# Two-layer decoder step with top-k attention, retention and MLPs

A Trainium2 kernel in Tile, and a series of changes to it. Each change is traced through the code, then its result is given.

The kernel runs one decoder step on 512 prompt tokens and 32 sample tokens, held transposed in eight `xT` tiles, through attention, a first MLP, retention and a second MLP. `run` streams weight blocks, splits the weights into high and low float32r parts, as `take_x` and `split_into` do for the activations, and accumulates three products per `k` in a two-bank `mm` tile. Each finished tile is handed to an evacuation, which waits in `held` while `finish_norm` still has to write the row scales `RB`; generators in `follow` and `side` interleave the remaining work between matmuls. SBUF tiles come from tagged pools such as `hs` and `xs` with 16 slots each. Tile derives the semaphores from the data dependencies and gives a slot on once the last reader of its tile is done.

## The inputs

The reference program's inputs, by name, type and shape:

~~~text
x_prompt: float32 [1, 512, 1024]
x_sample: float32 [8, 4, 1024]
cache_k: float32 [1, 40, 128, 2, 128]
cache_v: float32 [1, 40, 128, 2, 128]
cache_kidx: float32 [1, 40, 128, 64]
state_ret: float32 [1, 8, 4, 256, 512]
page_table: int32 [8, 4]
rel_bias: float32 [32, 8]
ln_mix: float32 [2, 1024]
ln_mlp: float32 [2, 1024]
att_w_in: float32 [1, 1024, 1860]
att_q_gain: float32 [1, 128]
att_k_gain: float32 [1, 128]
att_w_out: float32 [1, 1024, 1024]
ret_w_in: float32 [1, 1024, 6144]
ret_w_out: float32 [1, 2048, 1024]
mlp_w_in: float32 [2, 1024, 4096]
mlp_w_out: float32 [2, 4096, 1024]
~~~

## The kernel

This version passes the check below. Parts that the changes do not touch are left out, as marked.

~~~python
import math
from contextlib import ExitStack
import numpy as np
import concourse.bass as bass
import concourse.tile as tile
from concourse import mybir
from concourse._compat import with_exitstack
from concourse.masks import make_identity
import concourse._compat as _compat
def _warn_once_fixed(msg, *args, **kwargs):
    kwargs.pop("level", None)
_compat.warn_once_per_call_stack = _warn_once_fixed
_compat.log.warn_once_per_call_stack = _warn_once_fixed
try:
    import concourse.bass as _b
    _b.log.warn_once_per_call_stack = _warn_once_fixed
except Exception:
    pass
FT = mybir.dt.float32
FR = mybir.dt.float32r
BF = mybir.dt.bfloat16
I32 = mybir.dt.int32
AF = mybir.ActivationFunctionType
OP = mybir.AluOpType
D = 1024
KT = 8
SP = 512
NB = 8
TS = 4
NS = NB * TS
T = SP + NS
HALF = T // 2
TP = 640
NPG = 4
PG = 128
DFF = 4096
EPS = 1e-6
NEG = -1e30
CAUSAL = -3.0e38
TAKEN = -3.4e38
PRESENT = -3.2e38
DUMMY = 3.3e38
TOPK = 128
TOPK_S = 129
HEADS = 8
KVH = 2
RH = 4
NBK = 643
BLK_OFF = (0, 128, 384, 768)
_CA = {}
def _layout():
    off = 0
    for name, n in (("kdec", 16), ("kdecs", 4), ("bmask", 8), ("himask", 4), ("wselm", 64),
                    ("newmask", 64), ("seldup", 128), ("ei", 256), ("el", 256), ("s01", 32),
                    ("sneg", 32), ("atts", 128)):
        _CA[name] = (off, off + n)
        off += n
    return off
NCA = _layout()
def shape_constants():
    c = np.zeros((128, NCA), np.float32)
    def put(name, a):
        a = np.asarray(a, np.float64)
        lo, hi = _CA[name]
        c[:a.shape[0], lo:hi] = a.reshape(a.shape[0], -1)
# ... lines 66 to 74 left out
    hi, ti, real = w // 4, w % 4, w < 16
    put("himask", (hi[:, None] == np.arange(4)[None, :]) & real[:, None])
    bt = np.arange(32)
    bb, tt = bt // 4, bt % 4
    g = np.arange(2)
    same_i = (bb[None, None, :] == (4 * g[None, :, None] + q[:, None, None])) & \
             (tt[None, None, :] == ti[:, None, None]) & real[:, None, None]
    put("wselm", same_i)
    put("newmask", np.where(bb[None, None, :] == 4 * g[None, :, None] + q[:, None, None], 0.0, NEG))
    sd = np.zeros((68, 128))
    sd[np.arange(64), np.arange(64)] = 1
    sd[np.arange(64), 64 + np.arange(64)] = 1
    put("seldup", sd)
    put("ei", same_i.transpose(2, 1, 0))
    same_l = (bb[None, None, :] == (4 * g[None, :, None] + q[:, None, None])) & \
# ... lines 90 to 99 left out
    pos = np.concatenate([np.arange(SP), np.tile(SP + np.arange(TS), NB)]).astype(np.float32)
# ... lines 101 to 117 left out
def decoder_step(ctx, tc, x_prompt, x_sample, cache_k, cache_v, cache_kidx, state_ret, page_table,
# ... lines 119 to 123 left out
    V, A, G, PE, SY = nc.vector, nc.scalar, nc.gpsimd, nc.tensor, nc.sync
    base = ctx.enter_context(tc.tile_pool(name="base", bufs=1))
    wp = ctx.enter_context(tc.tile_pool(name="wp", bufs=2))
    hsp = ctx.enter_context(tc.tile_pool(name="hsp", bufs=16))
    xsp = ctx.enter_context(tc.tile_pool(name="xsp", bufs=16))
    tmp = ctx.enter_context(tc.tile_pool(name="tmp", bufs=2))
    dram = ctx.enter_context(tc.tile_pool(name="dram", bufs=1, space=bass.MemoryType.DRAM))
    PS = {}
    def open_psum(st, name, mm, a, b):
        pool = st.enter_context(tc.tile_pool(name=name, bufs=1, space=bass.MemoryType.PSUM))
        PS.update(pool=pool, mm=mm, a=a, b=b)
    def ps_mm():
        return PS["pool"].tile([128, 2, 512], FT, name="mm", tag="mm", bufs=PS["mm"])
    def ps_a():
        return PS["pool"].tile([128, 512], FT, name="pa", tag="pa", bufs=PS["a"])
    def ps_b():
        return PS["pool"].tile([128, 512], FT, name="pb", tag="pb", bufs=PS["b"])
    def raw_tile():
        return wp.tile([128, 2048], FT, name="raw", tag="raw", bufs=3)
    def hs_tile(dt=FR):
        return hsp.tile([128, T], dt, name="hs", tag="hs")
    def xs_tile(dt=FR):
        return xsp.tile([128, T], dt, name="xs", tag="xs")
    def halves(ps, rows=slice(0, 128)):
        return ps[rows, :, :HALF]
    def two(ap):
        return ap.rearrange("p (c n) -> p c n", c=2)
    follow, side, held = [], [], []
    norm = {"pending": False}
    def advance(gens, amount):
        while gens and amount > 0:
            try:
                amount -= next(gens[0])
            except StopIteration:
                gens.pop(0)
        return min(amount, 0.0) if gens else 0.0
    def finish(evac, i, ps):
        g = evac(i, ps)
        if g is not None:
            next(g)
            follow.append(g)
    def release():
        while held and not norm["pending"]:
            finish(*held.pop(0))
    def tick():
        for g in list(follow):
            try:
                next(g)
            except StopIteration:
                follow.remove(g)
        release()
        for s in side:
            s[2] = advance(s[0], s[2] + s[1])
    def settle():
        while follow or held:
            release()
            for g in list(follow):
                try:
                    next(g)
                except StopIteration:
                    follow.remove(g)
    def drain(first, *others):
        live = [first, *others]
        spent = [0.0] * len(live)
        while first:
            i = min((n for n in range(len(live)) if live[n]), key=lambda n: spent[n])
            try:
                spent[i] += next(live[i][0])
            except StopIteration:
                live[i].pop(0)
    xin, xin_s = [], []
    for c in range(4):
        xin.append([hs_tile(FT)[:, :512].rearrange("p (b d) -> p b d", b=2) for _ in range(2)])
        for i in range(2):
            (A if i else SY).dma_start(xin[c][i], x_prompt[0, 256 * i:256 * (i + 1), 256 * c:256 * (c + 1)]
# ... lines 199 to 202 left out
    grow = base.tile([34, 128], FT, name="grow")
# ... lines 204 to 207 left out
    ident = base.tile([128, 128], FT, name="ident")
    make_identity(nc, ident)
    ones = base.tile([128, 128], FT, name="ones")
    G.memset(ones, 1.0)
    xT = [base.tile([128, T], FT, name=f"x{k}") for k in range(KT)]
    XS = [None] * KT
    acc = base.tile([128, TP], FT, name="acc")
    G.memset(acc, 0.0)
    sqp = base.tile([128, TP], FT, name="sqp")
    G.memset(sqp, 0.0)
    gains = base.tile([128, 34], FT, name="gains")
    RB = base.tile([128, T], FT, name="RB")
    v1 = base.tile([128, 8], FT, name="v1")
    ca = base.tile([128, NCA], FT, name="ca")
    ptab = base.tile([1, NB * NPG], I32, name="ptab")
    def cst(name, rows=128):
        lo, hi = _CA[name]
        return ca[:rows, lo:hi]
    def rsqrt(x, n):
        h = tmp.tile([128, 20], I32, name="rsh")
        V.tensor_scalar(h[:, :n], x.bitcast(I32), 1, None, op0=OP.logical_shift_right)
        yi = tmp.tile([128, 20], I32, name="rsi")
        V.tensor_scalar(yi[:, :n], h[:, :n], -1.0, 1597463007.0, op0=OP.mult, op1=OP.add)
        y = yi[:, :n].bitcast(FT)
        a = tmp.tile([128, 20], FT, name="rsa")
        b = tmp.tile([128, 20], FT, name="rsb")
        out = tmp.tile([128, 20], FT, name="rso")
        for _ in range(3):
            V.tensor_tensor(a[:, :n], y, y, op=OP.mult)
            V.scalar_tensor_tensor(b[:, :n], a[:, :n], -0.5, x, op0=OP.mult, op1=OP.mult)
            V.scalar_tensor_tensor(out[:, :n], b[:, :n], 1.5, y, op0=OP.add, op1=OP.mult)
            y = out[:, :n]
        return out
    def token_sums(src):
        ps = ps_b()
        for b in range(5):
            PE.matmul(ps[:, b:b + 1], src[:, 128 * b:128 * (b + 1)], ones[:, 0:1], start=True, stop=True)
        return ps
    def diagonals(r):
        dg = tmp.tile([128, 4, 128], FT, name="dg", bufs=1)
        ds = tmp.tile([NS, NS], FT, name="ds")
        for b in range(4):
            V.tensor_scalar(dg[:, b, :], ident, r[:, b:b + 1], None, op0=OP.mult)
        V.tensor_scalar(ds, ident[:NS, :NS], r[:NS, 4:5], None, op0=OP.mult)
        return dg, ds
    def spread(dgs):
        dg, ds = dgs
        pa, pb = ps_a(), ps_b()
        PE.matmul(pa, ones, dg.rearrange("p b n -> p (b n)"), start=True, stop=True)
        PE.matmul(pb[:, :NS], ones[:NS, :], ds, start=True, stop=True)
        return pa, pb[:, :NS]
    def finish_norm(then=None):
        yield
        ps = token_sums(acc)
        V.tensor_scalar(v1[:, :5], ps[:, :5], 1.0 / D, EPS, op0=OP.mult, op1=OP.add)
        dgs = diagonals(rsqrt(v1[:, :5], 5))
        yield
        yield
        yield
        a, b = spread(dgs)
        A.activation(RB[:, :512], a, AF.Copy)
        V.tensor_copy(RB[:, 512:], b)
        if then:
            then()
        norm["pending"] = False
    def start_norm(then=None):
        norm["pending"] = True
        follow.append(finish_norm(then))
    def take_x(k, gi):
        xh, xl = XS[k] = (xs_tile(), xs_tile())
        g = gains[:, gi * 8 + k:gi * 8 + k + 1]
        A.activation(xh, xT[k], AF.Identity, scale=g)
        V.scalar_tensor_tensor(xl, xT[k], g, xh.bitcast(FT), op0=OP.mult, op1=OP.subtract)
        sq = tmp.tile([128, T], FT, name="sq")
        A.activation(sq, xT[k], AF.Square)
        if k == 0:
            G.tensor_copy(acc[:, :T], sq)
        else:
            G.tensor_tensor(acc[:, :T], sq, acc[:, :T], op=OP.add)
    def split_w(view, eng):
        nk, cols = view.shape[1], view.shape[2]
        wh = wp.tile([128, 1024], FR, name="wh", tag="wh", bufs=2)
        wl = wp.tile([128, 1024], FR, name="wl", tag="wl", bufs=2)
        h = wh[:, :nk * cols].rearrange("p (k c) -> p k c", k=nk)
        l = wl[:, :nk * cols].rearrange("p (k c) -> p k c", k=nk)
        A.activation(h, view, AF.Copy)
        eng.tensor_tensor(l, view, h.bitcast(FT), op=OP.subtract)
        return h, l
    def block(src, k0, nk, c0, cols, xs, evac, m=128, eng=None):
        raw = {}
        def view():
            if "v" not in raw:
                t = raw_tile()
                raw["v"] = t[:, :nk * cols].rearrange("p (k c) -> p k c", k=nk)
                SY.dma_start(raw["v"], src[128 * k0:128 * (k0 + nk), c0:c0 + cols]
                             .rearrange("(k p) c -> p k c", p=128))
            return raw["v"]
# ... lines 305 to 310 left out
    def run(units):
        hl = None
        for i, u in enumerate(units):
            if hl is None:
                hl = u["split"]()
            nxt = units[i + 1]["split"]() if i + 1 < len(units) else None
            if i + 2 < len(units):
                units[i + 2]["load"]()
            m = u["m"]
            for t in range(u["tiles"]):
                xs = u["xs"]() if callable(u["xs"]) else u["xs"]
                ps = ps_mm()
                n = len(xs)
                for k in range(n):
                    xh, xl = xs[k]
                    for w, xx in ((hl[0], (xh, xl)), (hl[1], (xh,))):
                        for x in xx:
                            for c in range(2):
                                PE.matmul(ps[:m, c, :HALF], w[:, k, m * t:m * (t + 1)], x[:, HALF * c:HALF * (c + 1)],
                                          start=(k == 0 and w is hl[0] and x is xh),
                                          stop=(k == n - 1 and w is hl[1]))
                    if k % 2:
                        if k == n - 1:
                            held.append((u["evac"], u["first"] + t, ps))
                            release()
                        tick()
            hl = nxt
    def dense8(src, c0, cols, evac, m=128, eng=None):
        return block(src, 0, 8, c0, cols, XS, evac, m, eng)
    def dense4(src, k0, xs, evac, eng=None):
        return block(src, k0, 4, 0, 512, xs, evac, eng=eng) + \
            block(src, k0, 4, 512, 512, xs, lambda m, ps: evac(m + 4, ps), eng=eng)
    def add_to_x(done=None):
        def evac(m, ps):
            V.tensor_tensor(two(xT[m]), halves(ps), two(xT[m]), op=OP.add)
            if done:
                return done(m)
        return evac
    def split_into(dst_h, dst_l, src):
        A.activation(dst_h, src, AF.Copy)
        V.tensor_tensor(dst_l, src, dst_h.bitcast(FT), op=OP.subtract)
    with ExitStack() as st:
        ap = st.enter_context(tc.tile_pool(name="att", bufs=1))
# ... lines 354 to 358 left out
        for k in range(KT):
            ps = ps_mm()
            for b in range(4):
                src = xin[k // 2][b // 2][:, b % 2, 128 * (k % 2):128 * (k % 2 + 1)]
                PE.transpose(ps[:, 0, 128 * b:128 * (b + 1)], src, ident)
            PE.transpose(ps[:, 1, :NS], xin_s[k // 4][:, 128 * (k % 4):128 * (k % 4 + 1)], ident[:NS, :NS])
            V.tensor_copy(xT[k][:, :SP], ps[:, 0, :])
            V.tensor_copy(xT[k][:, SP:], ps[:, 1, :NS])
            take_x(k, 0)
        SY.dma_start(ca, c_all)
        SY.dma_start(ptab, page_table.rearrange("b n -> (b n)").rearrange("(o n) -> o n", o=1))
        start_norm()
        brow_d = dram.tile([HEADS, 128, NBK], FT, name="brow_d")
        def make_bias():
            rb = ap.tile([32, HEADS], FT, name="rb")
            SY.dma_start(rb, rel_bias)
            for c, (lo, hi) in enumerate(((0, 512), (512, NBK))):
                n = hi - lo
                oh = raw_tile()[:32, :1024].rearrange("p (a n) -> p a n", a=2)
                SY.dma_start(oh[:, :, :n], c_bkt[:, :, lo:hi])
                yield 0.1
                pbk = ps_a()
                PE.matmul(pbk[:8, :n], rb, oh[:, 0, :n], start=True, stop=True)
                brow = ap.tile([8, 512], FT, name="brow", tag="KT", bufs=6)
                V.tensor_tensor(brow[:, :n], pbk[:8, :n], oh[:8, 1, :n], op=OP.add)
                SY.dma_start(brow_d[:, :, lo:hi], brow[:, None, :n].to_broadcast([HEADS, 128, n]))
                yield 0.5
        qiT = [hs_tile(FT) for _ in range(2)]
        kw = hs_tile(FT)[:68]
        kiT = hs_tile(FT)
        kitok = ap.tile([128, 5, 68], FT, name="kitok")
        SC, ready = {}, set()
        nmask = ap.tile([128, 1152], BF, name="nmask")
        qis = [ap.tile([128, 2, 4, 32], FT, name=f"qis{it}") for it in range(2)]
        for t in qis:
            G.memset(t, 0.0)
        def ev_qi(i, ps):
            V.tensor_tensor(two(qiT[i]), halves(ps), two(RB), op=OP.mult)
            for s in range(2):
                hi = 2 * i + s
                G.tensor_copy(qis[i][64 * s:64 * s + 64, :, :, 4 * hi:4 * hi + 4],
                              qiT[i][64 * s:64 * s + 64, SP:].rearrange("p (g j t) -> p g j t", g=2, j=4))
        def ev_kw(i, ps):
            V.tensor_tensor(two(kw), halves(ps, slice(0, 68)), two(RB[:68]), op=OP.mult)
            yield
            for c, (lo, hi) in enumerate(((0, 512), (512, T))):
                ps = ps_a()
                PE.matmul(ps[:, :hi - lo], cst("seldup", 68), kw[:, lo:hi], start=True, stop=True)
                A.activation(kiT[:, lo:hi], ps[:, :hi - lo], AF.Copy)
            ps = ps_b()
            for b in range(5):
                n = 128 if b < 4 else NS
                PE.transpose(ps[:n, 68 * b:68 * (b + 1)], kw[:, 128 * b:128 * b + n], ident[:68, :68])
            A.activation(kitok[:, :4, :], ps[:, :272].rearrange("p (b d) -> p b d", b=4), AF.Copy)
            A.activation(kitok[:NS, 4, :], ps[:NS, 272:340], AF.Copy)
            SY.dma_start(kidx_prompt[0, 0].rearrange("(b p) d -> p b d", p=128), kitok[:, :4, :64])
            SY.dma_start(kidx_sample[0].rearrange("b t d -> (b t) d"), kitok[:NS, 4, :64])
            side.append([deferred, 1.0, 0.0])
            side.append([picks, 1.0, 0.0])
        def scores(blk):
            W = 128 * (blk + 1)
            sc = SC[blk] = ap.tile([128, 512], FT, name="sc", tag="KT", bufs=6)[:, :W]
# ... lines 421 to 436 left out
        m8 = ap.tile([128, 8], FT, name="m8")
        def select(blk):
            W = 128 * (blk + 1)
# ... lines 440 to 449 left out
        wsel = ap.tile([128, 2, NS], FT, name="wsel")
        pages = []
        kid = {}
        ss = ap.tile([NS, T + 8], FT, name="ss")
        nsel = ap.tile([NS, T], BF, name="nsel")
        el = ap.tile([NS, 2, 128], BF, name="el")
        def load_kidx():
            kid["t"] = raw_tile().rearrange("p (b n d) -> p b n d", b=NB, n=NPG)
            for j in range(NB * NPG):
                r = SY.value_load(ptab[0:1, j:j + 1], min_val=0, max_val=cache_k.shape[1] - 1)
                pages.append(r)
                SY.dma_start(kid["t"][:, j // NPG, j % NPG, :],
                             cache_kidx[0][bass.ds(r, 1)].rearrange("o s d -> (o s) d"))
                if j % 4 == 3:
                    yield 0.5
        def sample_scores():
            for gr in range(2):
                ps = ps_b()
                PE.matmul(ps[:, :4], ei[:, gr, :], kitok[:NS, 4, 64:68], start=True, stop=True)
                wj = tmp.tile([128, 4], FT, name="wj")
                wc = tmp.tile([128, 1], FT, name="wc")
                V.scalar_tensor_tensor(wj, ps[:, :4], 1.0, cst("himask"), op0=OP.mult, op1=OP.mult, accum_out=wc)
                V.tensor_scalar(wsel[:, gr, :], cst("wselm").rearrange("p (g r) -> p g r", g=2)[:, gr, :],
                                wc, None, op0=OP.mult)
            V.tensor_copy(el, cst("el", NS).rearrange("p (g r) -> p g r", g=2))
            rls = []
            for gr in range(2):
                kis = []
                for j in range(4):
                    b = 4 * gr + j
                    kd = hs_tile(FT)[:, :512].rearrange("p (n a d) -> p n a d", n=NPG, a=2)
                    G.tensor_copy(kd, kid["t"][:, b, :, None, :].to_broadcast([128, NPG, 2, 64]))
                    ps = ps_b()
                    for n in range(NPG):
                        PE.transpose(ps[:, 128 * n:128 * (n + 1)], kd[:, n].rearrange("p a d -> p (a d)"), ident)
                    t = hs_tile(FT)[:, :512]
                    A.activation(t, ps, AF.Copy)
                    kis.append(t)
                    yield 0.4
                pi = ps_mm()
                for it in range(2):
                    for c, (lo, hi) in enumerate(((0, HALF), (HALF, SP))):
                        for j in range(4):
                            PE.matmul(pi[32 * j:32 * (j + 1), c, :hi - lo], qis[it][:, gr, j, :], kis[j][:, lo:hi],
                                      start=(it == 0), stop=False, skip_group_check=True, tile_position=(0, 32 * j))
                for it in range(2):
                    PE.matmul(pi[:, 1, SP - HALF:HALF], qis[it][:, gr].rearrange("p j r -> p (j r)"), kiT[:, SP:],
                              start=False, stop=(it == 1), skip_group_check=True)
                rl = hs_tile(FT)
                A.activation(two(rl), halves(pi), AF.Relu)
                rls.append(rl)
                yield 2.0
            pscore = ps_mm()
            for gr in range(2):
                for c in range(2):
                    PE.matmul(pscore[:NS, c, :HALF], wsel[:, gr, :], rls[gr][:, HALF * c:HALF * (c + 1)],
                              start=(gr == 0), stop=(gr == 1))
            V.tensor_copy(ss[:, :HALF], pscore[:NS, 0, :HALF])
            V.tensor_copy(ss[:, HALF:SP], pscore[:NS, 1, :SP - HALF])
            V.tensor_tensor(ss[:, SP:T], pscore[:NS, 1, SP - HALF:HALF], cst("s01", NS), op=OP.mult)
            V.tensor_tensor(ss[:, SP:T], ss[:, SP:T], cst("sneg", NS), op=OP.add)
            V.memset(ss[:, T:], DUMMY)
            ready.add("sample")
            yield 1.8
        s8 = ap.tile([NS, 8], FT, name="s8")
# ... lines 515 to 526 left out
        kT = [ap.tile([128, T], FT, name=f"kT{g}") for g in range(KVH)]
        ve = ap.tile([128, 5], FT, name="ve")
        vtok = ap.tile([128, 5, 256], FT, name="vtok")
        def head_norm(ps, gain, out):
            z = hs_tile(FT)
            A.activation(two(z), halves(ps), AF.Copy)
            A.activation(sqp[:, :T], z, AF.Square)
            yield
            s = token_sums(sqp)
            vv = tmp.tile([128, 8], FT, name="vv")
            V.scalar_tensor_tensor(vv[:, :5], s[:, :5], 1.0 / 128, ve[:, :5], op0=OP.mult, op1=OP.add)
            dgs = diagonals(rsqrt(vv[:, :5], 5))
            yield
            yield
            yield
            yield
            a, b = spread(dgs)
            V.scalar_tensor_tensor(out[:, :SP], z[:, :SP], gain, a, op0=OP.mult, op1=OP.mult)
            V.scalar_tensor_tensor(out[:, SP:], z[:, SP:], gain, b, op0=OP.mult, op1=OP.mult)
        def to_tokens(src, dst):
            pa, pb = ps_a(), ps_b()
            for b in range(4):
                PE.transpose(pa[:, 128 * b:128 * (b + 1)], src[:, 128 * b:128 * (b + 1)], ident)
            PE.transpose(pb[:NS, :128], src[:, SP:], ident)
            A.activation(dst[:, :4, :], pa.rearrange("p (b d) -> p b d", b=4), AF.Copy)
            A.activation(dst[:NS, 4, :], pb[:NS, :128], AF.Copy)
        def ev_k(g, ps):
            if g == 0:
                V.tensor_scalar(ve, v1[:, :5], EPS, None, op0=OP.mult)
            yield from head_norm(ps, gains[:, 33:34], kT[g])
            yield
            ktok = ap.tile([128, 5, 128], FT, name="ktok", tag="ktok")
            to_tokens(kT[g], ktok)
            SY.dma_start(k_prompt[0, 0, :, g, :].rearrange("(b p) d -> p b d", p=128), ktok[:, :4, :])
            SY.dma_start(k_sample[0, :, :, g, :].rearrange("b t d -> (b t) d"), ktok[:NS, 4, :])
        def ev_v(g, ps):
            z = hs_tile(FT)
            V.tensor_tensor(two(z), halves(ps), two(RB), op=OP.mult)
            yield
            to_tokens(z, vtok[:, :, 128 * g:128 * (g + 1)])
            if g:
                SY.dma_start(v_prompt[0, 0].rearrange("(b p) g d -> p b (g d)", p=128), vtok[:, :4, :])
                SY.dma_start(v_sample[0].rearrange("b t g d -> (b t) (g d)"), vtok[:NS, 4, :])
        gq = ap.tile([128, 1], FT, name="gq")
        V.tensor_scalar(gq, gains[:, 32:33], 128.0 ** -0.5, None, op0=OP.mult)
        Qs = []
        for g in range(KVH):
            t = ap.tile([128, 2, 4, HEADS, TS], FT, name=f"Qs{g}")
# ... lines 575 to 577 left out
        qv = ap.tile([128, 8, 5], FT, name="qv")
        QR = [None] * 2
        def ev_q(h, ps):
# ... lines 581 to 587 left out
            if h % 4 == 3:
                g = h // 4
                r = ap.tile([128, 4, 5], FT, name=f"qr{g}")
# ... lines 591 to 593 left out
                dq = ap.tile([NS, 4, NS], FT, name="dq")
# ... lines 595 to 605 left out
        OS = {}
        def prompt_heads(hs):
            H = {}
            def masks(h):
                s = H[h] = {}
                s["strip"] = ap.tile([128, 512], FT, name="strip", bufs=2)
                SY.dma_start(s["strip"], bass.AP(tensor=brow_d.tensor, offset=brow_d.offset + h * 128 * NBK + 131,
                                                 ap=[[NBK - 1, 128], [1, 512]]))
                P = ap.tile([128, 1280], FT, name="P", bufs=3)
# ... lines 615 to 620 left out
            def softmax(h):
                s = H[h]
                mx = tmp.tile([128, 4], FT, name="mx")
                sm = tmp.tile([128, 4], FT, name="sm")
                for blk in range(4):
                    W = 128 * (blk + 1)
                    ps = ps_a()
                    PE.matmul(ps[:, :W], qT[h][:, 128 * blk:128 * (blk + 1)], kT[h // 4][:, :W], start=True, stop=True)
                    lg = ap.tile([128, W], FT, name="lg", tag="KT", bufs=6)
# ... lines 630 to 640 left out
            def values(h):
                s = H[h]
                PT = []
                for j in range(4):
# ... lines 645 to 649 left out
                    t = ap.tile([128, n], FT, name=f"PT{j}", tag="KT", bufs=6)
                    if j % 2:
                        V.tensor_copy(t, ps[:, :n])
                    else:
                        A.activation(t, ps[:, :n], AF.Copy)
                    PT.append(t)
                    yield 0.06 * (4 - j)
                po = ps_a()
                for j in range(4):
                    PE.matmul(po[:, 128 * j:], vtok[:, j, 128 * (h // 4):128 * (h // 4 + 1)], PT[j],
                              start=(j == 0), stop=(j == 3))
                    yield 0.22 * (4 - j)
                oh_, ol_ = (xs_tile(), xs_tile()) if h in (2, 3) else (hs_tile(), hs_tile())
                OS[h] = (oh_, ol_)
                split_into(oh_[:, :SP], ol_[:, :SP], po)
            n = len(hs)
            for h in hs[:2]:
# ... lines 667 to 674 left out
        bs = ap.tile([128, 516], FT, name="bs", tag="ktok")
        def load_bs():
            for j in range(4):
                for h in range(HEADS):
                    SY.dma_start(bs[32 * j + 4 * h:32 * j + 4 * h + 4, :],
                                 bass.AP(tensor=brow_d.tensor, offset=brow_d.offset + h * 128 * NBK + 3,
                                         ap=[[NBK - 1, 4], [1, 516]]))
        def gather(cache, b0):
            t = raw_tile().rearrange("p (b n d) -> p b n d", b=2, n=NPG)
            for i in range(2 * NPG):
                SY.dma_start(t[:, i // NPG, i % NPG, :],
                             cache[0][bass.ds(pages[NPG * b0 + i], 1)].rearrange("o s g d -> (o s) (g d)"))
            return t
        osT = ap.tile([128, HEADS, NB, TS], FT, name="osT")
        def sample_group(gr):
            K = [gather(cache_k, 4 * gr), gather(cache_k, 4 * gr + 2)]
            Ps = ap.tile([128, T], FT, name="Ps")
# ... lines 692 to 694 left out
            nb = tmp.tile([128, NS], FT, name="nb")
# ... lines 696 to 703 left out
            for g in range(KVH):
                kts = []
                for j in range(4):
                    ps = ps_b()
                    for n in range(NPG):
                        PE.transpose(ps[:, 128 * n:128 * (n + 1)], K[j // 2][:, j % 2, n, 128 * g:128 * (g + 1)], ident)
                    t = xs_tile(FT)[:, :512]
                    if j % 2:
                        V.tensor_copy(t, ps)
                    else:
                        A.activation(t, ps, AF.Copy)
                    kts.append(t)
                    yield 0.3
                for c, (lo, hi) in enumerate(((0, HALF), (HALF, SP))):
                    for j in range(4):
                        PE.matmul(pl[32 * j:32 * (j + 1), c, :hi - lo],
# ... lines 720 to 725 left out
            mx = tmp.tile([128, 1], FT, name="mxs")
            sm = tmp.tile([128, 1], FT, name="sms")
# ... lines 728 to 732 left out
            V.tensor_scalar(Ps, Ps, sm, None, op0=OP.mult)
            Vc = [gather(cache_v, 4 * gr), gather(cache_v, 4 * gr + 2)]
            for _ in range(4):
                yield 1.0
            pt, pn = ps_b(), ps_b()
            for n in range(NPG):
                PE.transpose(pt[:, 128 * n:128 * (n + 1)], Ps[:, 128 * n:128 * (n + 1)], ident)
            PE.transpose(pn[:NS, :128], Ps[:, SP:], ident)
            PTs = xs_tile(FT)
            A.activation(PTs[:, :SP], pt, AF.Copy)
            PTn = ap.tile([NS, 128], FT, name="PTn")
            V.tensor_copy(PTn, pn[:NS, :128])
            yield 1.0
            po = ps_b()
            for n in range(NPG):
                for j in range(4):
                    PE.matmul(po[32 * j:32 * (j + 1), :256], PTs[:, 128 * n + 32 * j:128 * n + 32 * (j + 1)],
                              Vc[j // 2][:, j % 2, n, :], start=(n == 0), stop=False,
                              skip_group_check=True, tile_position=(0, 32 * j))
            PE.matmul(po[:, :256], PTn, vtok[:NS, 4, :], start=False, stop=True, skip_group_check=True)
            ot = ap.tile([128, 256], FT, name="ot")
# ... lines 754 to 763 left out
        def sample_into(h):
            s = osT[:, h].rearrange("p b t -> p (b t)")
            split_into(OS[h][0][:, SP:], OS[h][1][:, SP:], s)
# ... lines 767 to 769 left out
        def queries(g):
            units = []
            for c in range(2):
                units += dense8(w_in, 512 * g + 256 * c, 256, lambda i, ps, c=c: ev_q(4 * g + 2 * c + i, ps), eng=G)
            return units
        run(dense8(w_in, 1536, 256, ev_qi) + dense8(w_in, 1792, 68, ev_kw, m=68)
            + dense8(w_in, 1024, 256, ev_k, eng=G) + dense8(w_in, 1280, 256, ev_v, eng=G) + queries(0))
        settle()
        side.clear()
        drain(deferred, picks)
        drain(picks)
        load_bs()
        side.append([heads[:1], 1.6, 0.0])
        run(queries(1))
        settle()
        heads[:1] = side.pop()[0]
        drain([sample_group(0), sample_group(1)], heads)
        for h in range(4):
            sample_into(h)
        side.append([heads, 1.6, 0.0])
        run(dense4(att_w_out[0], 0, lambda: [OS[i] for i in range(4)], add_to_x()))
        settle()
        side.clear()
        drain(heads)
        for h in range(4, 8):
            sample_into(h)
        run(dense4(att_w_out[0], 4, lambda: [OS[4 + i] for i in range(4)], add_to_x(lambda m: take_x(m, 2))))
    def mlp(l, done):
        with ExitStack() as st:
            mp = st.enter_context(tc.tile_pool(name=f"mlp{l}", bufs=2))
            open_psum(st, f"mlp_ps{l}", 3, 1, 1)
            start_norm()
            H = {}
            def up(c):
                H[c] = []
                def ev(i, ps):
                    r = mp.tile([128, T], FT, name="r")
                    V.scalar_tensor_tensor(two(r), halves(ps), 0.0, two(RB), op0=OP.max, op1=OP.mult)
                    A.activation(r, r, AF.Square)
                    hh, hl = hs_tile(), hs_tile()
                    split_into(hh, hl, r)
                    H[c].append((hh, hl))
                return dense8(mlp_w_in[l], 512 * c, 256, ev) + dense8(mlp_w_in[l], 512 * c + 256, 256, ev)
# ... lines 813 to 821 left out
    with ExitStack() as st:
        rp = st.enter_context(tc.tile_pool(name="ret", bufs=1))
        open_psum(st, "ret_ps", 2, 2, 2)
        w_in = ret_w_in[0]
        rot = rp.tile([128, 2, T], FT, name="rot")
        SY.dma_start(rot, c_rot)
        def scale_rot():
            for i in range(2):
                V.tensor_tensor(rot[:, i, :], rot[:, i, :], RB, op=OP.mult)
        start_norm(scale_rot)
        gam4 = [float(np.exp(np.log1p(-np.exp2(-5.0 - h)) * 4.0)) for h in range(RH)]
        qarr = []
        atsr = []
        for i in range(2):
            t = rp.tile([128, 2, 2, 4, 32], FT, name=f"qarr{i}")
            G.memset(t, 0.0)
            qarr.append(t)
            t = rp.tile([NS, 4, 32], FT, name=f"atsr{i}")
            G.memset(t, 0.0)
            atsr.append(t)
        ST = {}
        def rotated(c0, name, s, key, after):
            def ev(i, ps):
                cos, sin = two(rot[:, 0, :]), two(rot[:, 1, :])
                if i == 0:
                    out = s[key] = [rp.tile([128, T], FT, name=f"{name}{j}", bufs=1) for j in range(2)]
                    V.tensor_tensor(two(out[0]), halves(ps), cos, op=OP.mult)
                    V.tensor_tensor(two(out[1]), halves(ps), sin, op=OP.mult)
                    yield
                else:
                    out = s[key]
                    b_ = rp.tile([128, T], FT, name="rotb", tag="tz", bufs=3)
                    V.tensor_tensor(two(b_), halves(ps), sin, op=OP.mult)
                    G.tensor_tensor(out[0], out[0], b_, op=OP.subtract)
                    c_ = rp.tile([128, T], FT, name="rotc", tag="tz", bufs=3)
                    V.tensor_tensor(two(c_), halves(ps), cos, op=OP.mult)
                    G.tensor_tensor(out[1], out[1], c_, op=OP.add)
                    yield
                    yield
                    yield
                    yield from after()
            return dense8(w_in, c0, 256, ev)
        def project(h):
            s = ST[h] = {"v": [], "vf": None, "g": []}
            def after_k():
                kr = s["k"]
                kd = s["kd"] = rp.tile([128, 4, 256], FT, name="ktd")
# ... lines 869 to 879 left out
                krep = rp.tile([128, 2, 4, NS], FT, name="krep")
# ... lines 881 to 886 left out
                kf = rp.tile([128, 256], FT, name="kf", tag="km", bufs=2)
                V.tensor_scalar(kf, ps[:, :256], cst("kdecs")[:, h:h + 1], None, op0=OP.mult)
                kst = s["kst"] = rp.tile([128, 256], FR, name="kst", bufs=2)
                A.activation(kst, kf, AF.Copy)
                V.tensor_tensor(kst[64:128, :], kf[64:128, :], kst[64:128, :].bitcast(FT), op=OP.subtract)
            def after_q():
                qa = qarr[h % 2]
                for dt in range(2):
                    for bb in range(2):
                        G.tensor_tensor(qa[:, dt, bb, :, 4 * bb:4 * bb + 4],
                                        s["q"][dt][:, SP + 16 * bb:SP + 16 * bb + 16].rearrange("p (j t) -> p j t", j=4),
                                        s["strip"][:, 512 + 16 * bb:512 + 16 * bb + 16].rearrange("p (j t) -> p j t", j=4),
                                        op=OP.mult)
                yield
            def ev_v(e, ps):
                if e == 0:
                    s["v"] += [rp.tile([128, 512], FT, name="vtk", bufs=6) for _ in range(4)]
                    s["vf"] = rp.tile([128, 512], FT, name="vf", bufs=1)
                vt, vf = s["v"], s["vf"]
                z = rp.tile([128, T], FT, name="vz", tag="tz", bufs=3)
                V.tensor_tensor(two(z), halves(ps), two(RB), op=OP.mult)
                vr = rp.tile([128, 4, NS], FT, name="vrep")
                G.tensor_copy(vr, z[:, None, SP:].to_broadcast([128, 4, NS]))
                yield
                pa = ps_a()
                for j in range(4):
                    PE.transpose(pa[:, 128 * j:128 * (j + 1)], z[:, 128 * j:128 * (j + 1)], ident)
                for j in range(4):
                    (A.copy if j % 2 else V.tensor_copy)(vt[j][:, 128 * e:128 * (e + 1)], pa[:, 128 * j:128 * (j + 1)])
                pb = ps_b()
                PE.transpose(pb[:, :128], vr.rearrange("p r n -> p (r n)"), ident)
                A.activation(vf[:, 128 * e:128 * (e + 1)], pb[:, :128], AF.Copy)
                if e == 3:
                    vst = s["vst"] = rp.tile([128, 512], FR, name="vst", bufs=1)
                    A.activation(vst, vf, AF.Copy)
                    for r in (1, 3):
                        V.tensor_tensor(vst[32 * r:32 * (r + 1), :], vf[32 * r:32 * (r + 1), :],
                                        vst[32 * r:32 * (r + 1), :].bitcast(FT), op=OP.subtract)
            def strip_load():
                s["strip"] = rp.tile([128, 544], FT, name="strip", bufs=2)
                SY.dma_start(s["strip"], c_ret[h])
            strip_load()
            kq = rotated(1024 + 256 * h, "kr", s, "k", after_k) + rotated(256 * h, "qr", s, "q", after_q)
            v = []
            for half in range(2):
                v += dense8(w_in, 2048 + 512 * h + 256 * half, 256, lambda i, ps, o=2 * half: ev_v(o + i, ps))
            return kq + v if h else v + kq
        def gate(h):
            def ev_g(i, ps):
                u = rp.tile([128, T], FT, name="gu", tag="tz", bufs=3)
                V.tensor_tensor(two(u), halves(ps), two(RB), op=OP.mult)
                g = hs_tile(FT)
                A.activation(g, u, AF.Sigmoid)
                G.tensor_tensor(g, g, u, op=OP.mult)
                ST[h]["g"].append(g)
            units = []
            for half in range(2):
                units += dense8(w_in, 4096 + 512 * h + 256 * half, 256, ev_g)
            return units
        def core(h):
# ... lines 947 to 951 left out
            def load_state(bb):
                S0 = []
                for jp in range(2):
                    t = raw_tile().rearrange("p (b d e) -> p b d e", b=2, d=2)
                    b0 = 4 * bb + 2 * jp
                    for i in range(2):
                        SY.dma_start(t[:, i], state_ret[0, b0 + i, h].rearrange("(d p) e -> p d e", p=128))
                    S0.append(t)
                state[bb] = S0
            am = rp.tile([128, 1280], FT, name="am")
# ... lines 962 to 984 left out
            for bb in range(2):
# ... lines 986 to 994 left out
                for j in range(4):
                    b = 4 * bb + j
                    km = rp.tile([128, 256], FR, name="km", tag="km", bufs=2)
# ... lines 998 to 1010 left out
            os_ = rp.tile([128, 512], FT, name="os", tag="tz", bufs=3)
            A.activation(os_, po, AF.Copy)
            yield 1.0
            osT = rp.tile([128, 4, NS], FT, name="osT")
            for e in range(4):
# ... lines 1016 to 1031 left out
                sq = sqp if e == 0 else tmp.tile([128, T], FT, name="sq")
# ... lines 1033 to 1037 left out
            for dt in range(2):
# ... lines 1039 to 1042 left out
                so = rp.tile([128, 512], FT, name="so", tag="tz", bufs=3)
                A.activation(so, ps, AF.Copy)
                SY.dma_start(ret_prompt[0, 0, h, 128 * dt:128 * (dt + 1), :], so)
                if dt == 0:
                    sums = token_sums(sqp)
                    vv = tmp.tile([128, 8], FT, name="vv")
# ... lines 1049 to 1051 left out
            ro = rp.tile([128, T], FT, name="ro", tag="tz", bufs=3)
# ... lines 1053 to 1061 left out
            yield 1.0
        def wout(h):
            return dense4(ret_w_out[0], 4 * h, lambda: ST[h]["o"],
                          add_to_x((lambda m: take_x(m, 3)) if h == RH - 1 else None))
        def during(units, gens, rate):
            side.append([gens, rate, 0.0])
            run(units)
            settle()
            drain(gens)
            side.clear()
        run(project(0))
        settle()
        for h in range(RH):
            during(gate(h) + (wout(h - 1) if h else []) + (project(h + 1) if h + 1 < RH else []), [core(h)], 0.85)
        run(wout(RH - 1))
        settle()
    yo = ctx.enter_context(tc.tile_pool(name="yo", bufs=2))
    def emit(m):
        yield
        pa, pb = ps_a(), ps_b()
        for b in range(4):
            PE.transpose(pa[:, 128 * b:128 * (b + 1)], xT[m][:, 128 * b:128 * (b + 1)], ident)
        PE.transpose(pb[:NS, :128], xT[m][:, SP:], ident)
        y = yo.tile([128, 5, 128], FT, name="y", bufs=2)
        A.activation(y[:, :4, :], pa.rearrange("p (b d) -> p b d", b=4), AF.Copy)
        V.tensor_copy(y[:NS, 4, :], pb[:NS, :128])
        SY.dma_start(y_prompt[0, :, 128 * m:128 * (m + 1)].rearrange("(b p) d -> p b d", p=128), y[:, :4, :])
        SY.dma_start(y_sample[:, :, 128 * m:128 * (m + 1)].rearrange("b t d -> (b t) d"), y[:NS, 4, :])
    mlp(1, emit)
_INS = ["x_prompt", "x_sample", "cache_k", "cache_v", "cache_kidx", "state_ret", "page_table",
        "rel_bias", "ln_mix", "ln_mlp", "att_w_in", "att_q_gain", "att_k_gain", "att_w_out",
        "ret_w_in", "ret_w_out", "mlp_w_in", "mlp_w_out"]
_CONSTS = ["c_all", "c_rot", "c_ret", "c_bkt"]
_OUTS = [((1, 512, 1024), "float32"), ((8, 4, 1024), "float32"), ((1, 1, 512, 2, 128), "float32"),
# ... lines 1096 to 1098 left out
def kernel(**inputs):
# ... lines 1100 to 1105 left out
    for name in _INS + _CONSTS:
        a = np.ascontiguousarray(given[name])
        arrays[f"in_{name}_dram"] = a
        args.append(nc.dram_tensor(f"in_{name}_dram", a.shape, mybir.dt.from_np(a.dtype), kind="ExternalInput").ap())
    for i, (shape, dtype) in enumerate(_OUTS):
        dt = mybir.dt.from_np(np.dtype(dtype))
        args.append(nc.dram_tensor(f"out_{i}_dram", shape, dt, kind="ExternalOutput").ap())
# ... lines 1113 to 1117 left out
~~~

## The check

Each version is built for the chip and then run in the instruction-level simulator with its race detector on. The run must end, and the outputs must be finite and agree with the reference within bounds. A version can fail by a data race (a PSUM bank conflict among them), a semaphore race, a deadlock, NaN or inf, wrong values, a read of memory that it has not written, or a refusal by the build. The simulator fills memory that was never written with NaN and refuses most reads of bytes that still belong to an earlier tile. Tile gives a tile its slot at its first write; tiles of one tag take their slots in the order in which the code first writes them, while other ready work may be reordered; a deadlock over slots is found when the kernel is built.

## Change 1, to the kernel above

~~~diff
--- before.py
+++ after.py
@@ -81,9 +81,9 @@
              (tt[None, None, :] == ti[:, None, None]) & real[:, None, None]
     put("wselm", same_i)
     put("newmask", np.where(bb[None, None, :] == 4 * g[None, :, None] + q[:, None, None], 0.0, NEG))
-    sd = np.zeros((68, 128))
-    sd[np.arange(64), np.arange(64)] = 1
-    sd[np.arange(64), 64 + np.arange(64)] = 1
+    sd = np.zeros((128, 128))
+    sd[p, p % 64] = 1
+    sd[p, 64 + p % 64] = 1
     put("seldup", sd)
     put("ei", same_i.transpose(2, 1, 0))
     same_l = (bb[None, None, :] == (4 * g[None, :, None] + q[:, None, None])) & \
@@ -389,21 +389,25 @@
         kitok = ap.tile([128, 5, 68], FT, name="kitok")
         SC, ready = {}, set()
         nmask = ap.tile([128, 1152], BF, name="nmask")
-        qis = [ap.tile([128, 2, 4, 32], FT, name=f"qis{it}") for it in range(2)]
-        for t in qis:
-            G.memset(t, 0.0)
+        qis = ap.tile([128, 2, 4, 32], FT, name="qis")
+        G.memset(qis, 0.0)
         def ev_qi(i, ps):
             V.tensor_tensor(two(qiT[i]), halves(ps), two(RB), op=OP.mult)
+            yield
+            pq = ps_b()
+            for s in range(2):
+                r = slice(64 * s, 64 * s + 64)
+                PE.matmul(pq[:, 32 * s:32 * s + 32], cst("seldup")[r], qiT[i][r, SP:], start=True, stop=True)
             for s in range(2):
                 hi = 2 * i + s
-                G.tensor_copy(qis[i][64 * s:64 * s + 64, :, :, 4 * hi:4 * hi + 4],
-                              qiT[i][64 * s:64 * s + 64, SP:].rearrange("p (g j t) -> p g j t", g=2, j=4))
+                V.tensor_copy(qis[:, :, :, 4 * hi:4 * hi + 4],
+                              pq[:, 32 * s:32 * s + 32].rearrange("p (g j t) -> p g j t", g=2, j=4))
         def ev_kw(i, ps):
             V.tensor_tensor(two(kw), halves(ps, slice(0, 68)), two(RB[:68]), op=OP.mult)
             yield
             for c, (lo, hi) in enumerate(((0, 512), (512, T))):
                 ps = ps_a()
-                PE.matmul(ps[:, :hi - lo], cst("seldup", 68), kw[:, lo:hi], start=True, stop=True)
+                PE.matmul(ps[:, :hi - lo], cst("seldup", 64), kw[:64, lo:hi], start=True, stop=True)
                 A.activation(kiT[:, lo:hi], ps[:, :hi - lo], AF.Copy)
             ps = ps_b()
             for b in range(5):
@@ -477,28 +481,28 @@
                 kis = []
                 for j in range(4):
                     b = 4 * gr + j
-                    kd = hs_tile(FT)[:, :512].rearrange("p (n a d) -> p n a d", n=NPG, a=2)
-                    G.tensor_copy(kd, kid["t"][:, b, :, None, :].to_broadcast([128, NPG, 2, 64]))
                     ps = ps_b()
-                    for n in range(NPG):
-                        PE.transpose(ps[:, 128 * n:128 * (n + 1)], kd[:, n].rearrange("p a d -> p (a d)"), ident)
-                    t = hs_tile(FT)[:, :512]
-                    A.activation(t, ps, AF.Copy)
-                    kis.append(t)
-                    yield 0.4
+                    for m in range(2):
+                        PE.transpose(ps[:, 128 * m:128 * (m + 1)],
+                                     kid["t"][:, b, 2 * m:2 * m + 2, :].rearrange("p a d -> p (a d)"), ident)
+                    if j % 2 == 0:
+                        kis.append(hs_tile(FT)[:, :512].rearrange("p (i n) -> p i n", i=2))
+                    A.activation(kis[-1][:, j % 2, :], ps[:, :256], AF.Copy)
+                    yield 0.2
                 pi = ps_mm()
-                for it in range(2):
-                    for c, (lo, hi) in enumerate(((0, HALF), (HALF, SP))):
-                        for j in range(4):
-                            PE.matmul(pi[32 * j:32 * (j + 1), c, :hi - lo], qis[it][:, gr, j, :], kis[j][:, lo:hi],
-                                      start=(it == 0), stop=False, skip_group_check=True, tile_position=(0, 32 * j))
-                for it in range(2):
-                    PE.matmul(pi[:, 1, SP - HALF:HALF], qis[it][:, gr].rearrange("p j r -> p (j r)"), kiT[:, SP:],
-                              start=False, stop=(it == 1), skip_group_check=True)
+                for n in range(NPG):
+                    r = slice(64 * (n % 2), 64 * (n % 2) + 64)
+                    for j in range(4):
+                        PE.matmul(pi[32 * j:32 * (j + 1), 0, 128 * n:128 * (n + 1)], qis[r, gr, j, :],
+                                  kis[j // 2][r, j % 2, 128 * (n // 2):128 * (n // 2 + 1)],
+                                  start=True, stop=True, skip_group_check=True, tile_position=(64 * (n % 2), 32 * j))
+                PE.matmul(pi[:, 1, :NS], qis[:64, gr].rearrange("p j r -> p (j r)"), kiT[:64, SP:],
+                          start=True, stop=True)
                 rl = hs_tile(FT)
-                A.activation(two(rl), halves(pi), AF.Relu)
+                A.activation(rl[:, :SP], pi[:, 0, :], AF.Relu)
+                A.activation(rl[:, SP:], pi[:, 1, :NS], AF.Relu)
                 rls.append(rl)
-                yield 2.0
+                yield 1.0
             pscore = ps_mm()
             for gr in range(2):
                 for c in range(2):
@@ -536,10 +540,8 @@
             vv = tmp.tile([128, 8], FT, name="vv")
             V.scalar_tensor_tensor(vv[:, :5], s[:, :5], 1.0 / 128, ve[:, :5], op0=OP.mult, op1=OP.add)
             dgs = diagonals(rsqrt(vv[:, :5], 5))
-            yield
-            yield
-            yield
-            yield
+            for _ in range(8):
+                yield
             a, b = spread(dgs)
             V.scalar_tensor_tensor(out[:, :SP], z[:, :SP], gain, a, op0=OP.mult, op1=OP.mult)
             V.scalar_tensor_tensor(out[:, SP:], z[:, SP:], gain, b, op0=OP.mult, op1=OP.mult)
~~~

The change builds one `qis` tile through `seldup` matmuls, scores pages in 64-row halves of unduplicated keys, and lengthens the wait in `head_norm` to eight ticks. Two things are to be checked: whether `dg`, with one buffer, can be handed from one `head_norm` to the next around `spread`, and whether the matmuls on both row halves fill bank 0 of `pi` without disturbing one another.

The two `ev_k` tiles are four ticks apart, and `head_norm` now waits eight, so the second `diagonals` stands in the code before the first `spread`. Its write of `dg` waits for the one slot. The first `spread` reads the earlier `dg`, `ds` and `ones` and needs nothing of the second, so the slot is handed on.

In `pi`, each `n` owns 128 columns, and `start=True` clears bits, not data. Yet even `n` uses rows 0–63 and odd `n` rows 64–127, both into bank 0 and the same quadrants. The Trainium skill's page "PSUM — Partial Sum Buffer" says that different row tiles must not write one bank and quadrant together and that software has to order them.

`ev_qi` meets this fault earlier, because it fills the `qis` that `sample_scores` reads. `pq` is 512 float32 columns, one bank. The matmul for `s` = 0 has its operands on rows 0–63, the one for `s` = 1 on rows 64–127; each writes 32 columns on all 128 partitions. They stand back to back on `PE` with no wait between, so the row tiles write that bank concurrently.

Verdict: it fails with a data race.

Result: the version failed with a data race.

~~~text
PsumBankConflict: PSUM bank conflict (core 0): PE WRITE(pb_409) and the earlier PE WRITE(pb_409) both use PSUM bank 6, partitions 0-31, and nothing orders them: the earlier instruction is PE instruction #138 and engine PE is only synchronized with PE instructions through #125. PSUM collision: two Tensor Engine matmuls from different row tiles (stationary operands at SBUF partitions 0 and 64, tiling mode 64x128) write the same PSUM bank quadrant (partitions 0-127 and 0-127) without ordering. The PE array runs different row tiles of one tiling mode concurrently; on trn2 this is NRT error 1004 (PSUM_COLLISION) at 4 or more fp32 columns per matmul and silently wrong sums at 1-2 columns. Order the two with a semaphore wait, or put them on different banks. (neuron-cc's scheduler fences such pairs, in a pass concourse does not run; Tile serializes the accesses to each PSUM bank.)
[cut]
~~~

## Change 2, to the kernel above

~~~diff
--- before.py
+++ after.py
@@ -171,12 +171,10 @@
                 next(g)
             except StopIteration:
                 follow.remove(g)
-        release()
         for s in side:
             s[2] = advance(s[0], s[2] + s[1])
     def settle():
-        while follow or held:
-            release()
+        while follow:
             for g in list(follow):
                 try:
                     next(g)
~~~

The change removes `release` from `tick` and `settle`, so held evacuations are issued only when `run` finishes a tile, and `settle` waits for `follow` alone. Two things are to be checked: whether `held` is empty whenever a `run` and its `settle` end, and whether evacuations issued back to back, such as two of `ev_v` sharing the `vrep` slot, can each get their tiles.

A tile of eight `k` calls `tick` four times, and `finish_norm`, with four `yield` lines, ends on the fifth call, at `k` = 1 of the second tile. `start_norm` is followed by two `ev_qi` tiles in attention, four tiles of `up` in the MLP and four `ev_v` tiles in `project(0)`. So one entry is held, and `release()` at the second tile's end pops it and the second one. Every later tile finds `norm["pending"]` false and pops its own entry, which leaves `held` empty when `settle` starts.

In retention `ev_v(0)` and `ev_v(1)` are then issued in a row. Their two `z` fit the three `tz` slots, and reading `ps` into `z` frees both `mm` slots. `vrep` has one slot, so the second `G.tensor_copy(vr, ...)` waits for the transpose of the first `vr`. That transpose stands later in the code, but it needs only the first `vr`, `ident` and a `pb` slot. It can be scheduled ahead of the waiting copy, and no circle forms.

Verdict: it passes the check.

Result: the version passed the check.

## Change 3, on top of change 2

~~~diff
--- before.py
+++ after.py
@@ -171,6 +171,7 @@
                 next(g)
             except StopIteration:
                 follow.remove(g)
+        release()
         for s in side:
             s[2] = advance(s[0], s[2] + s[1])
     def settle():
~~~

The change restores the `release` call in `tick`, after the `follow` loop, while `settle` still waits for `follow` alone. Two things are to be checked: whether every evacuation released in the middle of a tile comes after `finish_norm` has written `RB` and run its `then`, and whether no entry remains in `held` when `settle` returns or a PSUM pool closes.

`finish_norm` writes both parts of `RB`, runs `then()`, and only as its last statement sets `norm["pending"] = False`. In `tick` the loop over `follow` comes before the restored `release()`. With four ticks per tile, the fifth tick, at `k` = 1 of the second tile, ends the generator, and the same call releases the first tile's entry. Its reads of `RB`, and the later reads of `rot` in `rotated`, therefore stand in the code after the writes, and Tile orders them by that dependency. A generator that `release` appends is not in the `list(follow)` already walked; its next step comes in the following tick.

From that tick until the next `start_norm` the flag stays false, so `release()` in `run` pops each entry at its own tile's end. The runs after `start_norm` begin with two `ev_qi` tiles, the four tiles of `up`, or four `ev_v` tiles, so the fifth tick always falls inside them. `settle` thus has only `follow` to finish. Attention's last `run` has no `settle`, but `add_to_x` with `take_x` returns `None` and leaves nothing in `held` or `follow` when the pool closes.

Verdict: it passes the check.

Result: the version passed the check.
